# A change to a kernel

A Trainium2 kernel in raw Bass. Each change is traced through the code before it is run; then its result is given, and at the end why.

## The inputs

From the reference program:

~~~python
D_MODEL = 1024
BATCH = 1
SEQ = 512
DEPTH = 1
MEM_LEN = 256
EPS = 1e-6
POOL_WINDOWS = (2, 4, 8, 16)
POOL_GROUPS = len(POOL_WINDOWS)
POOL_GROUP_DIM = D_MODEL // 8
POOL_WIDTH = POOL_GROUPS * POOL_GROUP_DIM
MAX_WINDOW = max(POOL_WINDOWS)
SWA_HEAD_DIM = 64
SWA_HEADS = D_MODEL // SWA_HEAD_DIM
SWA_KV_HEADS = 2
SWA_GROUP = SWA_HEADS // SWA_KV_HEADS
SWA_WIDTH = SWA_HEADS * SWA_HEAD_DIM
SWA_KV_WIDTH = SWA_KV_HEADS * SWA_HEAD_DIM
WINDOW = 128
BLOCK = 128
ROPE_THETA = 10000.0
MEM_HEADS = 4
MEM_HEAD_DIM = D_MODEL // 8
MEM_WIDTH = MEM_HEADS * MEM_HEAD_DIM
N_BRANCHES = 3
IN_WIDTH = POOL_WIDTH + SWA_WIDTH + 2 * SWA_KV_WIDTH + MEM_WIDTH + N_BRANCHES * D_MODEL
PEER_HEADS = 8
N_KEYS = 128
N_EXPERTS = N_KEYS * N_KEYS
PEER_KEY_DIM = 256
PEER_HALF = PEER_KEY_DIM // 2
PEER_TOPK = 16
PEER_CHUNK = 128
NEG_INF = -1e30
kernel_name = "hybrid_pool_swa_mem_peer_block"
_drawn_inputs = setup_inputs
def setup_inputs(seed: int = 0) -> dict:
    key = jax.random.key(seed)
    ks = jax.random.split(key, 24)
    L, D = DEPTH, D_MODEL
    nrm = jax.random.normal
    x = nrm(ks[0], (BATCH, SEQ, D), jnp.float32)
    mem = nrm(ks[1], (BATCH, MEM_LEN, D), jnp.float32)
    positions = (jnp.arange(SEQ, dtype=jnp.int32)[None, :]
                 + jax.random.randint(ks[2], (BATCH, 1), 0, 1024, dtype=jnp.int32))
    return {
        "x": x,
        "mem": mem,
        "positions": positions,
        "norm1_g": 1.0 + 0.05 * nrm(ks[3], (L, D), jnp.float32),
        "mem_norm_g": 1.0 + 0.05 * nrm(ks[4], (L, D), jnp.float32),
        "w_in": nrm(ks[5], (L, D, IN_WIDTH), jnp.float32) * D ** -0.5,
        "w_pool": nrm(ks[6], (L, POOL_GROUPS, POOL_GROUP_DIM, POOL_GROUP_DIM), jnp.float32) * POOL_GROUP_DIM ** -0.5,
        "pool_scale": 1.0 + 0.1 * nrm(ks[7], (L, POOL_WIDTH), jnp.float32),
        "attn_sinks": 0.5 * nrm(ks[8], (L, SWA_HEADS), jnp.float32),
        "w_mem_kv": nrm(ks[9], (L, D, 2 * MEM_WIDTH), jnp.float32) * D ** -0.5,
        "w_branch_pool": nrm(ks[10], (L, POOL_WIDTH, D), jnp.float32) * POOL_WIDTH ** -0.5,
        "w_branch_swa": nrm(ks[11], (L, SWA_WIDTH, D), jnp.float32) * SWA_WIDTH ** -0.5,
        "w_branch_mem": nrm(ks[12], (L, MEM_WIDTH, D), jnp.float32) * MEM_WIDTH ** -0.5,
        "w_out": nrm(ks[13], (L, D, D), jnp.float32) * D ** -0.5,
        "norm2_g": 1.0 + 0.05 * nrm(ks[14], (L, D), jnp.float32),
        "peer_w_q": nrm(ks[15], (L, D, PEER_HEADS * PEER_KEY_DIM), jnp.float32) * D ** -0.5,
        "peer_sub_keys": nrm(ks[16], (L, PEER_HEADS, 2, N_KEYS, PEER_HALF), jnp.float32) * PEER_HALF ** -0.5,
        "peer_u": nrm(ks[17], (L, N_EXPERTS, D), jnp.float32) * D ** -0.5,
        "peer_v": nrm(ks[18], (L, N_EXPERTS, D), jnp.float32) * 0.5,
        "final_norm_g": 1.0 + 0.05 * nrm(ks[19], (D,), jnp.float32),
    }
def setup_inputs(seed=0):
    import zlib
    import numpy as np
    out = dict(_drawn_inputs(seed))
    spreads = {}
    factors = {'mem_norm_g': 3.722, 'attn_sinks': 8.0}
    for name, (base, spread) in spreads.items():
        noise = np.random.default_rng([zlib.crc32(name.encode()), seed]).standard_normal(out[name].shape)
        drawn = base * np.exp(spread * noise) if base else spread * noise
        out[name] = __import__('jax').numpy.asarray(drawn.astype(out[name].dtype))
    for name, factor in factors.items():
        out[name] = (out[name] * factor).astype(out[name].dtype)
    return out
~~~

## The kernel

This version passes the check below. Parts that the changes do not touch are left out, as marked.

~~~python
import math
from contextlib import ExitStack
import concourse.bass as bass
import numpy as np
from concourse import mybir
T, D, P = 512, 1024, 128
TT, KC = T // P, D // P
M = 256
MT = M // P
TD = T - P
DENSE = slice(P, T)
HEAD, WINDOW = 64, 128
# ... lines 13 to 21 left out
S_KM, S_VM, S_K, S_V, S_POOL = 0, 4, 8, 9, 10
S_Q, S_QM, S_GATE = 14, 22, 26
# ... lines 24 to 27 left out
S_U = S_PQ + 2 * PEER_H
S_EV = S_U + NI
CHUNKS = S_EV + NI
RAW = 4
Q_ORDER = [q // 2 + 4 * (q % 2) for q in range(8)]
R_KM, R_K, R_V, R_POOL, R_Q, R_QM, R_PQ, R_U = 0, 4, 5, 6, 10, 18, 22, 38
# ... lines 34 to 42 left out
QUARTERED = 28
# ... lines 44 to 66 left out
def build(nc, dram, out):
# ... lines 68 to 70 left out
    with ExitStack() as ctx:
# ... lines 72 to 90 left out
        raw = keep("raw", [RAW, D])
# ... lines 92 to 126 left out
        cosT = a("cosT", [T])
# ... lines 128 to 135 left out
        qr = a("qr", [2, T])
        swp = a("swp", [T])
        k_rot = Place(a.at)("k_rot", [T])
# ... lines 139 to 199 left out
        bank = [both01[:, 0:512], both01[:, 512:1024]]
        bank += [ctx.enter_context(nc.psum_tensor(f"bank{b}", [P, 512], f32)) for b in range(2, 8)]
        def mem_scores(u, n):
            return bank[2 + 2 * (u % 2) + n // 2][:, n % 2 * M:(n % 2 + 1) * M]
        def sem(name):
            return ctx.enter_context(nc.semaphore(name))
        raw_loaded = [sem(f"raw_loaded{i}") for i in range(RAW)]
        hi_ready, lo_ready, chunk_used = sem("hi_ready"), sem("lo_ready"), sem("chunk_used")
        value_lo_ready = sem("value_lo_ready")
        proj_read = sem("proj_read")
        mem_loaded, gains_loaded, small_loaded = sem("mem_loaded"), sem("gains_loaded"), sem("small_loaded")
        x_loaded = [sem(f"x_loaded{t}") for t in range(TT)]
        consts = sem("consts")
        pool_step, dve_step, act_step = sem("pool_step"), sem("dve_step"), sem("act_step")
        eps_set = sem("eps_set")
        std_ready = sem("std_ready")
        normed = sem("normed")
        turned = sem("turned")
        turned_hi, turned_lo = sem("turned_hi"), sem("turned_lo")
# ... lines 219 to 224 stand in the diff
        scored, score_read, capped = sem("scored"), sem("score_read"), sem("capped")
        expd, prob_ready = sem("expd"), sem("prob_ready")
        probT_done, probT_read = sem("probT_done"), sem("probT_read")
        attended = sem("attended")
        gated, branch_read = sem("gated"), sem("branch_read")
        merged, merged_hi, merged_lo = sem("merged"), sem("merged_hi"), sem("merged_lo")
        x2_ready = sem("x2_ready")
        sub_done, sub_read = sem("sub_done"), sem("sub_read")
        shifted, exp_final, retrieved = sem("shifted"), sem("exp_final"), sem("retrieved")
        spread, spread_read = sem("spread"), sem("spread_read")
        hot_ready, gate_mm, gate_read = sem("hot_ready"), sem("gate_mm"), sem("gate_read")
# ... lines 236 to 256 left out
        def _(sp):
# ... lines 258 to 260 left out
            def load(n, slot, fresh=False, value=None):
                if value is not None:
                    sp.wait_ge(value_lo_ready, value)
                elif not fresh:
                    sp.wait_ge(lo_ready, n - RAW + 1)
# ... lines 266 to 272 left out
            for n in range(2, RAW):
# ... lines 274 to 279 left out
            for dst, src in smalls:
                sp.dma_start(dst, src).then_inc(small_loaded, 16)
            first_u = S_U + AHEAD
            assert first_u % RAW == 0
            with sp.Fori(RAW, S_OUT // RAW * RAW + RAW + 1, RAW) as n0:
                for k in range(RAW):
                    load(n0 + k, k)
            sp.wait_ge(chunk_used, S_OUT)
            sp.dma_start(gain2[:, :], dram["gain2"].broadcast_to([P, D])).then_inc(gain2_loaded, 16)
            with sp.Fori(S_OUT // RAW * RAW + 2 * RAW, first_u - RAW + 1, RAW) as n0:
                for k in range(RAW):
                    load(n0 + k, k)
# ... lines 292 to 298 left out
            with sp.Fori(0, I_PLAIN // 2 - 2 + 1, 2) as j0:
                for k in range(RAW):
                    load(j0 * 2 + (first_u + k), (first_u + k) % RAW)
            def gate_block(b0, half, first=False):
                for k in range(PER):
                    at = I_PLAIN + half * PER + k
                    load(b0 * PER + (first_u + at), (first_u + at) % RAW)
# ... lines 306 to 312 left out
            with sp.Fori(2, BLOCKS - 1, 2) as b0:
# ... lines 314 to 322 left out
            def reload_g(group, slot, done=None):
                if done is not None:
# ... lines 325 to 328 left out
            for k in range(I_TAIL):
                at = I_PLAIN + I_GATES + k
                early = first_u + at - RAW + 1 - S_EV
                load(first_u + at, (first_u + at) % RAW, value=early if early > 0 else None)
# ... lines 333 to 349 left out
            def value_step(j0, k, more=True, again=True):
                if more:
                    load(j0 * 2 + (nxt + k), (nxt + k) % RAW, value=j0 * 2 + (nxt + k - RAW + 1 - S_EV))
# ... lines 353 to 360 left out
            with sp.Fori(1, NI // 16 - 1) as b0:
# ... lines 362 to 375 left out
        def _(pool):
# ... lines 377 to 386 left out
            step(pool.affine_select(out=mask[:, 0, :], in_=mask[:, 0, :], compare_op=ALU.is_ge, fill=NEG,
                                    base=-WINDOW, pattern=[[1, 2 * WINDOW]], channel_multiplier=0))
            pool.iota(iota_b[:, :], pattern=[[1, NKEYS]], base=0, channel_multiplier=0,
                      allow_small_or_imprecise_dtypes=True)
            pool.iota(grid16[:, :, :], pattern=[[1, TOPK], [0, TOPK]], base=0, channel_multiplier=0,
                      allow_small_or_imprecise_dtypes=True)
            pool.iota(rcnt[:, :, :], pattern=[[0, 4], [1, PAD]], base=1, channel_multiplier=0,
                      allow_small_or_imprecise_dtypes=True).then_inc(consts, 1)
            def low(n, k, pieces=1):
                pool.wait_ge(hi_ready, n + 1)
                for at in range(0, D, D // pieces):
                    cols = slice(at, at + D // pieces)
# ... lines 399 to 405 stand in the diff
                for k in range(RAW):
                    low(n0 + k, k)
            for n in range(S_U // RAW * RAW, S_U):
                low(n, n)
            table = dram["stream"].rearrange("n p c -> (n p) c")
            def gather(g):
                if g == 0:
                    pool.wait_ge(ids_ready, 1)
                if g >= SLOTS:
                    pool.wait_ge(dotted, g - SLOTS + 1)
                pool.indirect_dma_start(rows[:, g % SLOTS, :], None, table,
                                        bass.IndirectOffsetOnAxis(idx[:, g // HK, g % HK:g % HK + 1], 0)
                                        ).then_inc(gathered[g % SLOTS], 16)
            g = 0
            for c in range(2 * NI):
                if c < NI:
                    low(S_U + c, S_U + c)
# ... lines 423 to 426 left out
        def _(pe):
            passes = ((w_hi, 0), (w_hi, 1), (w_lo, 0))
            def chunk(n):
                pe.wait_ge(lo_ready, n + 1)
            def product(dst, slot, rhs, k0=0, k1=KC, r0=0, used=True, before=None):
                for k in range(k0, k1):
                    if before is not None:
                        before(k)
                    for wi, (w, low) in enumerate(passes):
                        last = pe.matmul(dst, w[:, slot, k * P:(k + 1) * P], rhs[low][:, r0 + k - k0, :],
                                         start=(k == k0 and wi == 0), stop=(k == k1 - 1 and wi == 2))
                if used:
                    last.then_inc(chunk_used, 1)
                return last
            def dense_product(dst, n, slot):
                pe.wait_ge(hi_ready, n + 1)
                for k in range(KC):
                    for low in range(2):
                        pe.matmul(dst, w_hi[:, slot, k * P:(k + 1) * P], hT[low][:, k, DENSE],
                                  start=(k == 0 and low == 0), stop=False)
                pe.wait_ge(lo_ready, n + 1)
                for k in range(KC):
                    last = pe.matmul(dst, w_lo[:, slot, k * P:(k + 1) * P], hT_hi[:, k, DENSE],
                                     start=False, stop=(k == KC - 1))
                last.then_inc(chunk_used, 1)
# ... lines 452 to 454 left out
            def project(n, rn, rhs, cols=T, strict=False, before=None):
                chunk(n)
                if strict:
                    pe.wait_ge(proj_read, rn)
                elif rn >= 2:
                    pe.wait_ge(proj_read, rn - 1)
                product(bank[0 if strict else rn % 2][:, 0:cols], n % 2, rhs, before=before)
# ... lines 462 to 480 left out
            def memory_keys(h):
                n = S_KM + h
                dst = bank[(R_KM + h) % 2][:, 0:M]
                pe.wait_ge(hi_ready, n + 1)
                if h >= 2:
                    pe.wait_ge(proj_read, R_KM + h - 1)
                for k in range(KC):
                    for low in range(2):
                        pe.matmul(dst, w_hi[:, n % 2, k * P:(k + 1) * P], memT[low][:, k, :],
                                  start=(k == 0 and low == 0), stop=False)
                pe.wait_ge(lo_ready, n + 1)
                for k in range(KC):
                    last = pe.matmul(dst, w_lo[:, n % 2, k * P:(k + 1) * P], memT_hi[:, k, :],
                                     start=False, stop=(k == KC - 1))
                last.then_inc(chunk_used, 1)
# ... lines 496 to 502 left out
            for q in range(4):
                pe.wait_ge(hi_ready, S_VM + q + 1)
                for low_m, w in ((0, w_hi), (1, w_hi), (0, w_lo)):
                    if w is w_lo:
                        pe.wait_ge(lo_ready, S_VM + q + 1)
                    for k in range(2):
                        for m in range(MT):
                            last = pe.matmul(bank[2 + m][:, :], memT[low_m][:, 2 * q + k, m * P:(m + 1) * P],
                                             w[:, q % 2, k * T:(k + 1) * T],
                                             start=(q == 0 and k == 0 and low_m == 0 and w is w_hi),
                                             stop=(q == 3 and k == 1 and w is w_lo))
                last.then_inc(chunk_used, 1)
                turn(xn, MT + 1, KC, 3 + q, first=True)
            turn(xn, MT + 1, KC, KC - 1, first=True)
            project(S_K, R_K, hT, before=split_ready(KC))
            project(S_V, R_V, hT)
            def turn_values():
                pe.wait_ge(proj_read, R_V + 1)
# ... lines 521 to 523 left out
            def mix(gi):
                pe.wait_ge(pooled, gi + 1)
                if gi >= 2:
                    pe.wait_ge(y_lo, gi - 1)
                pe.matmul(bank[6 + gi % 2][:, :], wpool[:, gi, :], ub[:, PAD:], start=True,
                          stop=True).then_inc(mixed, 1)
            for gi in range(4):
                project(S_POOL + gi, R_POOL + gi, hT)
                if gi == 0:
                    turn_values()
                else:
                    mix(gi - 1)
# ... lines 536 to 547 stand in the diff
                                         start=(k == 0 and wi == 0), stop=(k == KC - 1 and wi == 2))
                if k1 == KC:
                    last.then_inc(chunk_used, 1)
            def window_values(u, *query):
                kv = u % 2
                def turn_block(n):
                    pe.wait_ge(prob_ready, 4 * u + n + 1)
                    if 4 * u + n >= 2:
                        pe.wait_ge(probT_read, 4 * u + n - 1)
                    for h in range(2):
                        for half in range(n == 0, 2):
                            last = pe.transpose(bank[6 + n % 2][:, (2 * h + half) * P:(2 * h + half + 1) * P],
                                                prob[u % 2][:, n, h, half * P:(half + 1) * P], ident[:, :])
                    last.then_inc(probT_done, 1)
                def value_block(n):
                    pe.wait_ge(probT_read, 4 * u + n + 1)
                    first = int(n == 0)
                    for half in range(first, 2):
                        for h in range(2):
                            last = pe.matmul(bank[1][h * HEAD:(h + 1) * HEAD, n * P:(n + 1) * P],
                                             v_sb[:, kv, n - 1 + half, :],
                                             probT[:, n % 2, (2 * h + half) * P:(2 * h + half + 1) * P],
                                             start=(half == first), stop=(half == 1))
                    return last
                for j in range(2):
                    turn_block(2 * j)
                    turn_block(2 * j + 1)
                    query_part(*query, 4 * j, 4 * j + 4)
                    if j == 0 and u >= 1:
                        pe.wait_ge(y_lo, 4 + u)
                    value_block(2 * j)
                    last = value_block(2 * j + 1)
                last.then_inc(attended, 1)
            def memory_values(u, between):
                for j in range(2):
                    pe.wait_ge(prob_ready, 32 + 4 * u + 2 * j + 2)
                    pe.wait_ge(probT_read, 32 + 2 * u + j - 1)
                    for n in (2 * j, 2 * j + 1):
                        for half in range(2):
                            last = pe.transpose(bank[6 + j][:, (n % 2 * 2 + half) * P:(n % 2 * 2 + half + 1) * P],
                                                prob[u % 2][:, n, 0, half * P:(half + 1) * P], ident[:, :])
                    last.then_inc(probT_done, 1)
                between()
                pe.wait_ge(y_lo, 12 + u)
                for j in range(2):
                    pe.wait_ge(probT_read, 32 + 2 * u + j + 1)
                    for n in (2 * j, 2 * j + 1):
                        for half in range(2):
                            last = pe.matmul(bank[1][:, n * P:(n + 1) * P], vm[:, half, u * P:(u + 1) * P],
                                             probT[:, j, (n % 2 * 2 + half) * P:(n % 2 * 2 + half + 1) * P],
                                             start=(half == 0), stop=(half == 1))
                last.then_inc(attended, 1)
# ... lines 600 to 602 left out
            for u in range(8):
                kv = u % 2
                pe.wait_ge(rotated, 1 + u + 1)
                if u >= 1:
                    pe.wait_ge(score_read, 4 * u)
                for n in range(TT):
                    for h in range(2):
                        last = pe.matmul(bank[2 + 2 * h + n // 2][:, n % 2 * 2 * WINDOW:(n % 2 + 1) * 2 * WINDOW],
                                         qr[h * HEAD:(h + 1) * HEAD, u % 2, n * P:(n + 1) * P],
                                         kdup[h * HEAD:(h + 1) * HEAD, kv, n * P:n * P + 2 * WINDOW],
                                         start=True, stop=True)
                        if n % 2:
                            last.then_inc(scored, 1)
# ... lines 616 to 622 stand in the diff
                n = S_GATE + GATE_CHUNKS * dc + b
                chunk(c0 * GATE_CHUNKS + n)
                product(bank[GATE_BANKS[b]][:, :], n % 2, hT)
            for u in range(4):
                pe.wait_ge(proj_read, R_QM + u + 1)
                pe.wait_ge(score_read, 32 if u < 2 else 32 + 4 * (u - 1))
                for n in range(TT):
                    last = pe.matmul(mem_scores(u, n), qr[:, u % 2, n * P:(n + 1) * P], kmT[:, u, :],
                                     start=True, stop=True)
# ... lines 632 to 640 stand in the diff
                else:
                    pe.wait_ge(score_read, 44)
                    memory_values(2, lambda: branch_gate(0, 0, 1))
            memory_values(3, lambda: branch_gate(0, 0, 2))
            def branches(c0, dc, before=None):
                n = S_GATE + GATE_CHUNKS * dc + 3
                if before is None:
                    pe.wait_ge(branch_read, c0 * 3 + (3 * dc + 3))
                else:
                    before()
                chunk(c0 * GATE_CHUNKS + n)
                product(bank[5][:, :], n % 2, yT, 0, 8, 8)
# ... lines 653 to 665 left out
            with pe.Fori(2, KC - 2 + 1, 2) as c0:
                for dc in range(2):
                    gates_and_branches(c0, dc)
            def spread_sum(slot, lhs, first, before=None, order=range(TT)):
                for t in order:
                    if before is not None:
                        before(t)
                    for w, low_l in ((w_hi, 0), (w_lo, 0), (w_hi, 1)):
                        for half in range(2):
                            last = pe.matmul(bank[2 * t + half][:, :], lhs[low_l][:, t * P:(t + 1) * P],
                                             w[:, slot, half * 512:(half + 1) * 512],
                                             start=first and low_l == 0 and w is w_hi, stop=False)
                last.then_inc(chunk_used, 1)
# ... lines 679 to 688 left out
            def out_tile(k, t, fresh=False):
# ... lines 690 to 692 left out
                for w, lhs in ((w_hi, mg_hi), (w_hi, mg_lo), (w_lo, mg_hi)):
                    if fresh and w is w_lo:
                        pe.wait_ge(lo_ready, S_OUT + k + 1)
                    for half in range(2):
                        last = pe.matmul(bank[2 * t + half][:, :], lhs[:, k, t * P:(t + 1) * P],
                                         w[:, (S_OUT + k) % 2, half * 512:(half + 1) * 512],
                                         start=False, stop=(k == KC - 1 and w is w_lo))
# ... lines 700 to 706 left out
            out_tile(KC - 2, 3).then_inc(chunk_used, 1)
            out_tile(KC - 1, 3).then_inc(chunk_used, 1)
# ... lines 709 to 725 left out
            def queries(c0, dc, before=None):
                rn = R_PQ + dc
                chunk(c0 + (S_PQ + dc))
                pe.wait_ge(proj_read, c0 + (rn - 1))
                product(bank[rn % 2][:, :], (S_PQ + dc) % 2, hT, before=before)
            def sub_scores(c0, dc):
                b = dc % 2
                pe.wait_ge(proj_read, c0 + (R_PQ + dc + 1))
# ... lines 734 to 739 left out
            with pe.Fori(0, 2 * PEER_H - 3, 2) as c0:
# ... lines 741 to 746 left out
            def experts(i0, di):
                n, rn = S_U + di, R_U + di
                pe.wait_ge(proj_read, rn - 1 + i0)
                dense_product(bank[6 + rn % 2][:, 0:TD], n + i0, n % 2)
            with pe.Fori(0, I_PLAIN - I_SPREAD - 2 + 1, 2) as i0:
# ... lines 752 to 762 left out
            with pe.Fori(0, I_GATES - 2 + 1, 2) as i0:
# ... lines 764 to 775 left out
            with pe.Fori(I_PLAIN + I_GATES, NI - 1, 2) as i0:
# ... lines 777 to 784 left out
            def weigh(i0, di, first=False):
# ... lines 786 to 789 left out
                for t in range(1, TT):
                    if first and t == TT - 1:
                        pe.wait_ge(proj_read, R_U + NI)
# ... lines 793 to 799 left out
                last.then_inc(chunk_used, 1)
# ... lines 801 to 813 left out
            with pe.Fori(2, NI - 2 - 2 + 1, 2) as i0:
# ... lines 815 to 820 left out
            weigh_tile(NI - 2, 3, ready=True).then_inc(chunk_used, 1)
            weigh_tile(NI - 1, 3, ready=True).then_inc(chunk_used, 1)
        @block.scalar
        def _(act):
# ... lines 825 to 827 left out
            def split(base, loop=0):
                slot = base % RAW
                act.wait_ge(raw_loaded[slot], loop * (16 // RAW) + (base // RAW + 1) * 16)
                if base >= 2:
                    act.wait_ge(chunk_used, loop + (base - 1))
                act.activation(w_hi[:, base % 2, :], raw[:, slot, :], ACT.Copy).then_inc(hi_ready, 1)
# ... lines 834 to 844 left out
            for k in range(KC):
                act.wait_ge(turned, k + 1)
                act.activation(memT_hi[:, k, :], bank[k][:, 0:M], ACT.Copy,
                               scale=gains[:, 1, k:k + 1]).then_inc(turned_hi, 1)
            def deviation(dst, src, t, col):
                step(act.activation(dst[:, t, :], src[:, t, :], ACT.Square, accum_out=ssum[:, col:col + 1]))
                act.activation(std[:, col:col + 1], ssum[:, col:col + 1], ACT.Sqrt, scale=1.0 / D,
                               bias=eps[:, :]).then_inc(std_ready, 1)
            def turn_high(gain, base, k):
                act.wait_ge(turned, base + k + 1)
                act.activation(hT_hi[:, k, :], bank[k if gain == 2 else 4 + k % 4][:, :], ACT.Copy,
# ... lines 856 to 859 left out
            for h in range(4):
# ... lines 861 to 863 left out
                act.wait_ge(chunk_used, S_KM + h + 1)
                split(S_KM + h + 2)
                act.activation(kmT[:, h, :], bank[(R_KM + h) % 2][:, 0:M], ACT.Copy).then_inc(proj_read, 1)
                if h >= 1:
                    turn_high(0, KC, h - 1)
            for q in range(4):
                split(S_VM + q + 2)
                turn_high(0, KC, 3 + q)
            turn_high(0, KC, KC - 1)
            for m in range(MT):
                last = act.activation(vm[:, m, :], bank[2 + m][:, :], ACT.Copy)
            last.then_inc(vm_read, 1)
# ... lines 876 to 892 stand in the diff
            act.activation(vT[:, :], bank[R_V % 2][:, :], ACT.Copy).then_inc(proj_read, 1)
            def double_keys():
                act.wait_ge(rotated, 1)
                for kv in range(2):
                    for h in range(2):
                        last = act.activation(kdup[h * HEAD:(h + 1) * HEAD, kv, WINDOW:],
                                              k_rot[kv * HEAD:(kv + 1) * HEAD, :], ACT.Copy)
                last.then_inc(k_ready, 1)
            def place_values():
                act.wait_ge(v_turned, 1)
                vb = bank[5][:, :].rearrange("p (t c) -> p t c", t=TT)
                for kv in range(2):
                    last = act.activation(v_sb[:, kv, :, :], vb[:, :, kv * HEAD:(kv + 1) * HEAD], ACT.Copy)
                last.then_inc(v_ready, 1)
            def mix_high(gi):
                act.wait_ge(mixed, gi + 1)
                act.activation(yT_hi[:, gi, :], bank[6 + gi % 2][:, :], ACT.Copy,
                               scale=pscale[:, gi:gi + 1]).then_inc(y_hi, 1)
            for gi in range(4):
                split(S_POOL + gi + 2)
                if gi == 0:
                    double_keys()
                if gi == 1:
                    place_values()
# ... lines 917 to 927 stand in the diff
            def turn_probs(count, made, first_n=0):
                for n in range(first_n, count):
                    act.wait_ge(probT_done, made + n + 1)
                    first = int(made < 32 and n == 0)
                    blocks = "p (h f q) -> p h f q"
                    act.activation(probT[:, n % 2, :].rearrange(blocks, h=2, f=2)[:, :, first:, :],
                                   bank[6 + n % 2][:, :].rearrange(blocks, h=2, f=2)[:, :, first:, :],
                                   ACT.Copy).then_inc(probT_read, 1)
            def outputs_high(row, made):
                act.wait_ge(attended, made)
                act.activation(yT_hi[:, row, :], bank[1][:, :], ACT.Copy).then_inc(y_hi, 1)
            next_q(0)
            for u in range(8):
                if u >= 1:
                    turn_probs(2, 4 * (u - 1))
                split(S_Q + u + 3)
# ... lines 944 to 958 left out
            for u in range(4):
                turn_probs(2, 28 if u == 0 else 32 + 2 * (u - 1))
                split(S_Q + 8 + u + 3)
# ... lines 962 to 974 left out
            for c in range(KC):
                base = S_GATE + GATE_CHUNKS * c
                for q in range(GATE_CHUNKS):
# ... lines 978 to 983 left out
                    if q < 3:
                        act.wait_ge(chunk_used, base + q + 1)
                        act.activation(sg[:, q, :], bank[GATE_BANKS[q]][:, :], ACT.Sigmoid).then_inc(gated, 1)
                act.wait_ge(merged, c + 1)
                act.activation(mg_hi[:, c:c + 1, :], part[:, 0:1, :], ACT.Copy).then_inc(merged_hi, 1)
# ... lines 989 to 1000 left out
            with act.Fori(0, 2 * PEER_H - 4 + 1, 4) as c0:
                for dc in range(4):
                    base = S_PQ + dc
                    act.wait_ge(chunk_used, base + 1 + c0)
                    split(base + 2, loop=c0)
                    act.activation(qs[:, dc % 2, :], bank[(R_PQ + dc) % 2][:, :], ACT.Copy).then_inc(proj_read, 1)
            def gelu(i0, di, j0):
                base = S_U + di
                split(base + 2, loop=i0)
                act.wait_ge(chunk_used, base + 1 + i0)
# ... lines 1011 to 1013 left out
                act.activation(abuf[:, di % 4, :], bank[6 + (R_U + di) % 2][:, 0:TD],
                               ACT.Gelu_apprx_tanh).then_inc(proj_read, 1)
                if di % 2:
                    at = di % 4 // 2
                    act.wait_ge(proj_read, i0 + (R_U + di + 1))
# ... lines 1019 to 1023 left out
            with act.Fori(2, (I_PLAIN - 8) // 2 + 1, 2) as j0:
# ... lines 1025 to 1031 left out
            def gates_out(b0, first=False):
                for half in range(2):
                    if not first:
                        act.wait_ge(g_stored[half], b0 * (4 * 16))
                    for k in range(PER):
                        di = half * PER + k
                        gelu(b0 * (2 * PER) + I_PLAIN, di, b0 * PER + I_PLAIN // 2)
                        for b in range(2):
                            act.wait_ge(gate_mm, b0 * (4 * PER) + (2 * di + b + 1))
                            t0 = k * TOK_I + b * TOK_I // 2
                            act.activation(gstage[:, half, :, t0:t0 + TOK_I // 2].rearrange("p i t -> p t i"),
                                           bank[2 + b][:, :].rearrange("p (t i) -> p t i", i=NKEYS),
                                           ACT.Copy, scale=1.0 / GATE_SCALE).then_inc(gate_read, 1)
            gates_out(0, first=True)
            with act.Fori(1, BLOCKS // 2) as b0:
                gates_out(b0)
            def weigh_high(i0, di):
                act.wait_ge(weighted, i0 + (di + 1))
                act.activation(wT_hi[:, di % 2, :], wf[:, di % 2, :], ACT.Copy).then_inc(weighted_hi, 1)
            with act.Fori((I_PLAIN + I_GATES) // 2, (NI - 8) // 2 + 1, 2) as j0:
# ... lines 1052 to 1061 left out
            with act.Fori(0, GELU_I - 4 + 1, 4) as i0:
# ... lines 1063 to 1065 left out
            with act.Fori(GELU_I, NI - 4 - 4 + 1, 4) as i0:
# ... lines 1067 to 1081 left out
        def _(dve):
# ... lines 1083 to 1087 left out
            def normalise(dst, src, t, col):
                dve.tensor_scalar(dst[:, t, :], src[:, t, :], rstd[:, col:col + 1], None, ALU.mult).then_inc(normed, 1)
# ... lines 1090 to 1094 left out
            for k in range(KC):
                dve.wait_ge(turned_hi, k + 1)
                dve.scalar_tensor_tensor(out=memT_lo[:, k, :], in0=bank[k][:, 0:M],
                                         scalar=gains[:, 1, k:k + 1], in1=memT_hi[:, k, :].bitcast(f32),
                                         op0=ALU.mult, op1=ALU.subtract).then_inc(turned_lo, 1)
# ... lines 1100 to 1111 left out
            def turn_low(gain, base, k):
                dve.wait_ge(turned_hi, base + k + 1)
                dve.scalar_tensor_tensor(out=hT_lo[:, k, :], in0=bank[k if gain == 2 else 4 + k % 4][:, :],
                                         scalar=gains[:, gain, k:k + 1], in1=hT_hi[:, k, :].bitcast(f32),
                                         op0=ALU.mult, op1=ALU.subtract).then_inc(turned_lo, 1)
            def whole_turns(quarter):
                step(dve.tensor_scalar(turns, ang, 1.0 / two_pi, quarter, ALU.mult, ALU.add))
                step(dve.tensor_scalar(turns, turns, magic, None, ALU.add))
                step(dve.tensor_scalar(turns, turns, -magic, None, ALU.add))
            def take_turns(dst):
                step(dve.scalar_tensor_tensor(out=posf, in0=turns, scalar=-c1, in1=ang, op0=ALU.mult, op1=ALU.add))
                step(dve.scalar_tensor_tensor(out=dst[:, :], in0=turns, scalar=-c2, in1=posf, op0=ALU.mult, op1=ALU.add))
                step(dve.scalar_tensor_tensor(out=posf, in0=turns, scalar=-c3, in1=dst[:, :], op0=ALU.mult, op1=ALU.add))
            def clamp_angle(dst, quarter, made):
                step(dve.tensor_scalar(turns, posf, quarter * two_pi, limit, ALU.add, ALU.min))
                dve.tensor_scalar(dst[:, :], turns, -limit, None, ALU.max).then_inc(angles, 1)
                dve.wait_ge(angles, made)
            step(dve.tensor_copy(posf, pos_i[:, :]))
            step(dve.tensor_scalar(ang, posf, freq[:, 0:1], None, ALU.mult))
# ... lines 1131 to 1135 left out
            clamp_angle(sinT, 0.0, 1)
            turn_low(0, KC, 3)
            whole_turns(0.25)
            turn_low(0, KC, 4)
            take_turns(cosT)
            turn_low(0, KC, 5)
            clamp_angle(cosT, 0.25, 2)
            turn_low(0, KC, 6)
            turn_low(0, KC, 7)
            dve.wait_ge(consts, 2)
            for gi, w in enumerate(POOL_WINDOWS):
                last = dve.tensor_scalar(rcnt[:, gi, :], rcnt[:, gi, :], float(w), None, ALU.min)
# ... lines 1148 to 1162 stand in the diff
                    dve.wait_ge(proj_read, R_V + 1)
                if gi >= 1:
                    dve.wait_ge(pooled, gi)
                dve.tensor_copy(sA[:, PAD:], bank[(R_POOL + gi) % 2][:, :]).then_inc(proj_read, 1)
                dve.wait_ge(proj_read, R_POOL + gi + 1)
                if gi >= 1:
                    dve.wait_ge(mixed, gi)
                step(dve.tensor_scalar(ub[:, PAD:], sA[:, PAD:], -1.0, None, ALU.mult))
                src, dst = sA, sB
                for lv in range(gi + 1):
                    sh = 1 << lv
                    step(dve.tensor_tensor(dst[:, PAD:], src[:, PAD:], src[:, PAD - sh:PAD + T - sh], ALU.add))
                    src, dst = dst, src
                w = POOL_WINDOWS[gi]
                step(dve.tensor_tensor(dst[:, PAD:2 * PAD], src[:, PAD:2 * PAD], rcnt[:, gi, :], ALU.mult))
                step(dve.scalar_tensor_tensor(out=ub[:, 2 * PAD:], in0=src[:, 2 * PAD:], scalar=1.0 / w,
                                              in1=ub[:, 2 * PAD:], op0=ALU.mult, op1=ALU.add))
                dve.tensor_tensor(ub[:, PAD:2 * PAD], dst[:, PAD:2 * PAD], ub[:, PAD:2 * PAD],
                                  ALU.add).then_inc(pooled, 1)
            def mix_low(gi):
                dve.wait_ge(y_hi, gi + 1)
                dve.scalar_tensor_tensor(out=yT_lo[:, gi, :], in0=bank[6 + gi % 2][:, :],
                                         scalar=pscale[:, gi:gi + 1], in1=yT_hi[:, gi, :].bitcast(f32),
                                         op0=ALU.mult, op1=ALU.subtract).then_inc(y_lo, 1)
            for gi in range(4):
# ... lines 1188 to 1194 stand in the diff
                dve.tensor_tensor(yT_lo[:, row, :], bank[1][:, :], yT_hi[:, row, :].bitcast(f32),
# ... lines 1196 to 1202 stand in the diff
                    j, h = b // 2, b % 2
                    dve.wait_ge(scored, 4 * u + b + 1)
                    for n in (2 * j, 2 * j + 1):
                        last = dve.tensor_tensor_reduce(
                            pr[:, n, h, :], bank[2 + 2 * h + j][:, n % 2 * 2 * WINDOW:(n % 2 + 1) * 2 * WINDOW],
# ... lines 1208 to 1215 stand in the diff
                snk = sinks[:, 2 * u:2 * u + 2].unsqueeze(1).broadcast_to([P, TT, 2])
                dve.tensor_scalar(negm[:, :], mcap[:, :], -1.0, None, ALU.mult)
# ... lines 1218 to 1225 stand in the diff
                    step(dve.tensor_tensor(den[:, cols], rsum[:, cols], sexp[:, cols], ALU.add))
                    step(dve.reciprocal(rinv[:, cols], den[:, cols]))
                    for n in (2 * j, 2 * j + 1):
                        for h in range(2):
                            last = dve.tensor_scalar(pr[:, n, h, :], pr[:, n, h, :],
                                                     rinv[:, 2 * n + h:2 * n + h + 1], None, ALU.mult)
                        last.then_inc(prob_ready, 1)
            for u in range(4):
                for n in range(TT):
                    dve.wait_ge(scored, 32 + 2 * u + n // 2 + 1)
                    last = dve.reduce_max(mx[:, n:n + 1], mem_scores(u, n), AX.X)
                step(last)
                dve.wait_ge(probT_done, 28 if u == 0 else 32 + 2 * (u - 1))
                dve.tensor_scalar(negm[:, 0:TT], mx[:, 0:TT], -(P ** -0.5), None, ALU.mult).then_inc(capped, 1)
# ... lines 1240 to 1246 left out
                for n in range(TT):
                    dve.tensor_scalar(prob[u % 2][:, n, 0, :], prob[u % 2][:, n, 0, :], rinv[:, n:n + 1], None,
                                      ALU.mult).then_inc(prob_ready, 1)
# ... lines 1250 to 1253 left out
            with dve.Fori(0, KC) as c:
                step.value, step.made = c * per_turn + first_step, 0
                dve.wait_ge(gated, c * 3 + 6)
                dve.wait_ge(chunk_used, c * GATE_CHUNKS + (S_GATE + GATE_CHUNKS))
                for q, b in enumerate(BRANCH_BANKS):
                    dve.tensor_tensor(part[:, q, :], sg[:, q, :], bank[b][:, :], ALU.mult).then_inc(branch_read, 1)
# ... lines 1260 to 1268 left out
            def add_input(t):
                if t < TT - 1:
                    dve.wait_ge(summed, t + 1)
                else:
                    dve.wait_ge(chunk_used, S_PQ)
# ... lines 1274 to 1313 left out
            dve.wait_ge(proj_read, R_U)
            dve.wait_ge(gain2_loaded, 16)
            dve.tensor_tensor(both01[:, :], x2n[:, 0, :], gain2[:, :], ALU.mult)
# ... lines 1317 to 1321 left out
            def expert_dot(k0, dk):
                slot = dk % SLOTS
                dve.wait_ge(gathered[slot], k0 * (16 // SLOTS) + (dk // SLOTS + 1) * 16)
                dve.scalar_tensor_tensor(out=rows[:, slot, :], in0=rows[:, slot, :], scalar=1.0, in1=both01[:, :],
                                         op0=ALU.mult, op1=ALU.mult, accum_out=asel[:, bass.ds(k0 + dk, 1)]
                                         ).then_inc(dotted, 1)
            work, dots = -DOT_LEAD, None
            def spend(us):
                nonlocal work, dots
                if dots is not None:
# ... lines 1332 to 1358 left out
            def retrieve(t):
# ... lines 1360 to 1390 left out
                dve.tensor_tensor(pairs2, pairs2,
                                  top2[:, :, :, :].rearrange("p q n e -> p (q n) e").unsqueeze(2).broadcast_to(by_two),
                                  ALU.mult)
# ... lines 1394 to 1400 left out
                for q, dst in ((0, IF), (1, JF)):
                    dve.tensor_tensor(dst[:, t, :].rearrange("p (h k) -> p h k", k=TOPK),
# ... lines 1403 to 1406 left out
            for q, first_row in enumerate((CHUNKS * P, S_EV * P)):
                dve.tensor_scalar(first_id[:, :], IF[:, 0, :], float(P), float(first_row), ALU.mult, ALU.add)
# ... lines 1409 to 1422 left out
            dve.tensor_tensor(rows3, rows3, gsm[:, :].unsqueeze(2).broadcast_to([P, TT * PEER_H, TOPK]),
                              ALU.mult).then_inc(retrieved, 1)
# ... lines 1425 to 1431 left out
            dve.tensor_scalar(G2[:, 0, :, :], pairs(bank[4][:, 0:TD]), GATE_SCALE, None, ALU.mult)
            dve.tensor_scalar(GT[:, :], bank[4][:, 0:TD], GATE_SCALE, None, ALU.mult).then_inc(spread_read, 1)
# ... lines 1434 to 1440 left out
            def one_hots(i0, di, dot, first=False):
# ... lines 1442 to 1451 left out
                for q in range(GATE_PARTS):
                    last = dve.tensor_tensor(ohI[:, di % 2, q, :, :].rearrange(wide, e=2),
                                             hotIJ[:, di % 2, 0, :, :].rearrange(wide, e=2),
                                             over_keys(G2[:, q, toks, :]), ALU.mult)
# ... lines 1456 to 1458 left out
            with dve.Fori(SLOTS, I_GATES - SLOTS + 1, SLOTS) as i0:
# ... lines 1460 to 1463 left out
            def weigh(i0, di, first=False):
# ... lines 1465 to 1468 left out
                if not first:
                    dve.wait_ge(chunk_used, i0 + (S_EV + di - 1))
                tiles = "p (b t) -> p b t"
                dve.tensor_tensor(wf[:, di % 2, :].rearrange(tiles, b=BLOCKS),
                                  a_in[:, di % 8, :].rearrange(tiles, b=BLOCKS),
                                  g_in[:, di // GROUP, :, di % GROUP, :], ALU.mult).then_inc(weighted, 1)
                dve.wait_ge(hi_ready, i0 + (S_EV + di + 1))
                if first:
                    dve.wait_ge(chunk_used, S_EV + di - 1)
                dve.tensor_tensor(w_lo[:, di % 2, :], raw[:, (S_EV + di) % RAW, :], w_hi[:, di % 2, :].bitcast(f32),
# ... lines 1479 to 1482 left out
            def value_dot(k):
# ... lines 1484 to 1487 left out
                if k == 0:
                    last = dve.tensor_scalar(both01[:, :], rows[:, slot, :], wsel[:, 0:1], None, ALU.mult)
                else:
                    last = dve.scalar_tensor_tensor(out=both01[:, :], in0=rows[:, slot, :], scalar=wsel[:, k:k + 1],
                                                    in1=both01[:, :], op0=ALU.mult, op1=ALU.add)
                last.then_inc(dotted, 1)
            def final_sum(t):
# ... lines 1495 to 1500 left out
                else:
                    dve.wait_ge(chunk_used, CHUNKS)
# ... lines 1503 to 1506 left out
            def final_scale(t):
                dve.wait_ge(final_std, t + 1)
                step(dve.reciprocal(rstd[:, t:t + 1], std[:, t:t + 1]))
                dve.scalar_tensor_tensor(out=x_sb[:, t, :], in0=x_sb[:, t, :], scalar=rstd[:, t:t + 1],
                                         in1=gfin[:, :], op0=ALU.mult, op1=ALU.mult).then_inc(final_ready, 1)
            dots = HK - LEFT_DOTS
            for i in range(NI):
                weigh(i // 16 * 16, i % 16, first=(i < 2))
                if i == GELU_I:
                    dve.wait_ge(selected, 1)
                    step(dve.tensor_tensor(wsel[:, :], asel[:, :], FV[:, 0, :], ALU.mult))
# ... lines 1518 to 1534 left out
def layout(inputs):
# ... lines 1536 to 1539 left out
    k0 = q0 + swa_w
    v0 = k0 + kv_w
# ... lines 1542 to 1549 left out
    chunks.append(cols(w_in, slice(k0, k0 + P)))
# ... lines 1551 to 1599 left out
~~~

## The check

Each version is built for the chip and then run in the instruction-level simulator with its race detector on. The run must end, and the outputs must be finite and agree with the reference within bounds. A version can fail by a data race, a semaphore race, a deadlock, NaN or inf, wrong values, a read of memory that it has not written, or a refusal by the build. The simulator fills memory that was never written with NaN and refuses most reads of bytes that still belong to an earlier tile. The race detector takes semaphore waits and drains, with what follows from them, as order. Queue order serves between TensorE's matmuls and transposes, except in the row-tile case below; on another engine it does not order a compute instruction's write after an earlier compute instruction's read, whatever the distance. It also counts as data races, when nothing orders them, two engines on one PSUM bank and 32-partition quadrant, reads included; two matmuls from different row tiles of one tiling mode into one bank and quadrant; and two Pool instructions in which different Q7 cores both read or both write the same 16 partitions, the cores being counted from each operand's start partition. A wait on an engine's compute instruction covers its earlier compute instructions. Most reads of SBUF or PSUM bytes last written under another tensor's name are refused, padding included.

## Change 1, to the kernel above

~~~diff
--- before.py
+++ after.py
@@ -219,6 +219,7 @@
         vm_read = sem("vm_read")
         angles, sines = sem("angles"), sem("sines")
         swapped, rotated = sem("swapped"), sem("rotated")
+        cosined = sem("cosined")
         k_ready, v_ready, v_turned = sem("k_ready"), sem("v_ready"), sem("v_turned")
         pooled, mixed = sem("pooled"), sem("mixed")
         y_hi, y_lo = sem("y_hi"), sem("y_lo")
@@ -399,7 +400,24 @@
                     last = pool.tensor_tensor(w_lo[:, k % 2, cols], raw[:, k % RAW, cols],
                                               w_hi[:, k % 2, cols].bitcast(f32), ALU.subtract)
                 last.then_inc(lo_ready, 1)
-            with pool.Fori(0, QUARTERED - RAW + 1, RAW) as n0:
+            with pool.Fori(0, S_Q + 2 - RAW + 1, RAW) as n0:
+                for k in range(RAW):
+                    low(n0 + k, k, pieces=4)
+            def swap_query(q):
+                pool.wait_ge(proj_read, R_Q + q + 1)
+                pool.wait_ge(rotated, 1 + q)
+                pool.wait_ge(lo_ready, S_Q + (max(q, 1) + 2))
+                for qd in range(4):
+                    last = pool.tensor_copy(swp[32 * qd:32 * qd + 32, :],
+                                            qr[32 * (qd ^ 1):32 * (qd ^ 1) + 32, q % 2, :])
+                last.then_inc(swapped, 1)
+                pool.wait_ge(swapped, 1 + q + 1)
+            low(S_Q + 2, S_Q + 2, pieces=4)
+            swap_query(0)
+            for q in range(1, 8):
+                swap_query(q)
+                low(S_Q + q + 2, S_Q + q + 2, pieces=4)
+            with pool.Fori(S_Q + 10, QUARTERED - RAW + 1, RAW) as n0:
                 for k in range(RAW):
                     low(n0 + k, k, pieces=4)
             with pool.Fori(QUARTERED, S_U // RAW * RAW - RAW + 1, RAW) as n0:
@@ -536,12 +554,10 @@
             for u in range(2):
                 project(S_Q + u, R_Q + u, hT)
             mix(3)
-            def query_part(n, rn, swaps, k0, k1):
+            def query_part(n, rn, k0, k1):
                 if k0 == 0:
                     chunk(n)
                     pe.wait_ge(proj_read, rn)
-                    if swaps is not None:
-                        pe.wait_ge(swapped, swaps)
                 for k in range(k0, k1):
                     for wi, (w, low) in enumerate(passes):
                         last = pe.matmul(bank[0][:, :], w[:, n % 2, k * P:(k + 1) * P], hT[low][:, k, :],
@@ -616,7 +632,7 @@
                 if u == 1:
                     pe.wait_ge(y_lo, 4)
                 if u >= 1:
-                    window_values(u - 1, S_Q + u + 2, R_Q + u + 2, 1 + u + 2 if u < 7 else None)
+                    window_values(u - 1, S_Q + u + 2, R_Q + u + 2)
                 else:
                     project(S_Q + u + 2, R_Q + u + 2, hT)
             def branch_gate(c0, dc, b):
@@ -632,9 +648,9 @@
                     if n % 2:
                         last.then_inc(scored, 1)
                 if u == 0:
-                    window_values(7, S_QM + 2, R_QM + 2, None)
+                    window_values(7, S_QM + 2, R_QM + 2)
                 elif u == 1:
-                    memory_values(0, lambda: query_part(S_QM + 3, R_QM + 3, None, 0, KC))
+                    memory_values(0, lambda: query_part(S_QM + 3, R_QM + 3, 0, KC))
                 elif u == 2:
                     pe.wait_ge(proj_read, R_QM + 4)
                     memory_values(1, lambda: branch_gate(0, 0, 0))
@@ -876,17 +892,21 @@
             act.wait_ge(angles, 2)
             act.activation(cosT[:, :], cosT[:, :], ACT.Sin).then_inc(sines, 1)
             act.activation(sinT[:, :], sinT[:, :], ACT.Sin, scale=freq[:, 1:2]).then_inc(sines, 1)
-            def swap(j, rn, n):
-                act.wait_ge(chunk_used, n + 1)
-                if j >= 1:
-                    act.wait_ge(rotated, j)
-                b = rn % 2 if j < 3 else 0
+            def swap_keys():
+                act.wait_ge(chunk_used, S_K + 1)
                 for qd in range(4):
                     last = act.activation(swp[32 * qd:32 * qd + 32, :],
-                                          bank[b][32 * (qd ^ 1):32 * (qd ^ 1) + 32, :], ACT.Copy)
+                                          bank[R_K % 2][32 * (qd ^ 1):32 * (qd ^ 1) + 32, :], ACT.Copy)
                 last.then_inc(swapped, 1)
+            def take_query(q):
+                act.wait_ge(chunk_used, S_Q + q + 1)
+                act.wait_ge(proj_read, R_Q + q)
+                if q >= 2:
+                    act.wait_ge(scored, 4 * (q - 1))
+                act.activation(qr[:, q % 2, :], bank[(R_Q + q) % 2 if q < 2 else 0][:, :],
+                               ACT.Copy).then_inc(proj_read, 1)
             split(S_K + 2)
-            swap(0, R_K, S_K)
+            swap_keys()
             split(S_V + 2)
             act.wait_ge(chunk_used, S_V + 1)
             act.wait_ge(proj_read, R_K + 1)
@@ -917,11 +937,11 @@
                 if gi >= 1:
                     mix_high(gi - 1)
             split(S_Q + 2)
-            swap(1, R_Q, S_Q)
+            take_query(0)
             mix_high(3)
             def next_q(n):
                 if n + 1 < 8:
-                    swap(2 + n, R_Q + n + 1, S_Q + n + 1)
+                    take_query(n + 1)
                 else:
                     act.wait_ge(chunk_used, S_Q + n + 2)
                     act.activation(qr[:, (n + 1) % 2, :], bank[0][:, :], ACT.Copy).then_inc(proj_read, 1)
@@ -1148,15 +1168,21 @@
             step(last)
             step(dve.reciprocal(rcnt[:, :, :], rcnt[:, :, :]))
             dve.wait_ge(sines, 2)
-            def rotate_bank(j, rn, dst):
-                dve.wait_ge(swapped, j + 1)
-                dve.tensor_tensor(dst, bank[rn % 2 if j < 3 else 0][:, :], cosT[:, :], ALU.mult).then_inc(proj_read, 1)
-            def rotate(j, rn, dst, bank_done=False):
-                if not bank_done:
-                    rotate_bank(j, rn, dst)
+            def turn_by_sines(dst):
                 step(dve.tensor_tensor(swp[:, :], swp[:, :], sinT[:, :], ALU.mult))
                 dve.tensor_tensor(dst, dst, swp[:, :], ALU.add).then_inc(rotated, 1)
-            rotate(0, R_K, k_rot[:, :])
+            def rotate_keys():
+                dve.wait_ge(swapped, 1)
+                dve.tensor_tensor(k_rot[:, :], bank[R_K % 2][:, :], cosT[:, :], ALU.mult).then_inc(proj_read, 1)
+                dve.wait_ge(proj_read, R_K + 1)
+                turn_by_sines(k_rot[:, :])
+            def rotate_query(q):
+                dve.wait_ge(swapped, 1 + q + 1)
+                dst = qr[:, q % 2, :]
+                dve.tensor_tensor(dst, dst, cosT[:, :], ALU.mult).then_inc(cosined, 1)
+                dve.wait_ge(cosined, q + 1)
+                turn_by_sines(dst)
+            rotate_keys()
             def window(gi):
                 dve.wait_ge(chunk_used, S_POOL + gi + 1)
                 if gi == 0:
@@ -1188,7 +1214,7 @@
                 window(gi)
                 if gi >= 1:
                     mix_low(gi - 1)
-            rotate(1, R_Q, qr[:, 0, :])
+            rotate_query(0)
             mix_low(3)
             def outputs_low(row, made):
                 dve.wait_ge(y_hi, made)
@@ -1196,7 +1222,6 @@
                                   ALU.subtract).then_inc(y_lo, 1)
             for u in range(8):
                 pr = prob[u % 2]
-                turned_q = (2 + u, R_Q + u + 1, qr[:, (u + 1) % 2, :])
                 if u >= 2:
                     dve.wait_ge(probT_done, 4 * (u - 1))
                 for b in range(4):
@@ -1208,8 +1233,6 @@
                             mask[:, min(n, 1), :], HEAD ** -0.5, sinks[:, 2 * u + h:2 * u + h + 1], ALU.add, ALU.max,
                             mcap[:, 2 * n + h:2 * n + h + 1])
                     last.then_inc(score_read, 1)
-                    if b == 0 and u < 7:
-                        rotate_bank(*turned_q)
                     if b == 1 and u >= 2:
                         outputs_low(8 + u - 2, 4 + u - 1)
                 dve.wait_ge(score_read, 4 * (u + 1))
@@ -1218,8 +1241,7 @@
                 dve.tensor_tensor(sdiff[:, :].rearrange("p (n h) -> p n h", h=2), snk,
                                   mcap[:, :].rearrange("p (n h) -> p n h", h=2), ALU.subtract).then_inc(capped, 1)
                 if u < 7:
-                    dve.wait_ge(proj_read, R_Q + u + 2)
-                    rotate(*turned_q, bank_done=True)
+                    rotate_query(u + 1)
                 for j in range(2):
                     cols = slice(4 * j, 4 * j + 4)
                     dve.wait_ge(expd, 2 * u + j + 1)
~~~

### Trace

1. The diff's hunks in order:
   - A new semaphore `cosined`.
   - Pool: the quartered loop of `low` is cut into 0..15, single `low(16)`..`low(23)`, and 24..27. Between them `swap_query(0..7)` copies `qr` quadrants into `swp`.
   - PE: `query_part` loses its `swapped` wait and its argument. Three callers are altered to match.
   - ACT: `swap` becomes `swap_keys` (bank 0 to `swp`) and `take_query` (bank to `qr`, increments `proj_read`). The calls follow in three places.
   - DVE: `rotate_bank`/`rotate` become `turn_by_sines`, `rotate_keys` and `rotate_query`. The early `rotate_bank` at `b == 0` is gone, and `rotate_query(u + 1)` follows `capped`.

2. Pool coverage of chunks. `Fori(0, 13, 4)` runs n0 = 0, 4, 8, 12, so chunks 0..15. Then come `low(16)`, `swap_query(0)`, and for q = 1..7 `swap_query(q)` with `low(16+q)`, so 17..23. `Fori(24, 25, 4)` has one trip, 24..27, and the next loop begins at `QUARTERED` = 28. No chunk is skipped or repeated. Slots: `low(17, 17)` uses `w_lo` slot 1 and raw slot 1, and 24 % 4 = 0 keeps k aligned.

3. Can two Pool instructions touch the same 16 partitions from different cores? A copy starting at partition 32 counts its cores from there, while `low` spans all 128, so an overlap would count as a race.
   - Before the copies stands `pool.wait_ge(lo_ready, S_Q + (max(q, 1) + 2))`. For q = 0 it is 17, reached by `low(16)`. For q = 1 it is 17 again, with no `low` since. For q = 2 it is 18 (`low(17)`), and for q = 7 it is 23 (`low(22)`). Each names exactly the last preceding `low`.
   - After them stands `wait_ge(swapped, 1 + q + 1)`: keys give 1, query 0 gives 2, query 7 gives 9. The next `low` or copy cannot start sooner.
   - Among the four copies, writes go to 0, 32, 64, 96 and reads come from 32, 0, 96, 64: disjoint blocks on both sides.

   The Trainium skill's GPSIMD page says consecutive Pool instructions are no barrier between Q7 cores. These two waits supply that barrier.

4. Are the copies legal? Both operands are SBUF and cover 32 partitions from quadrant starts. Pool could not read the banks, since the PSUM page gives GpSimd no access, but `take_query` moves the query into SBUF first. The sources are `qr[..., q % 2, :]`, written under that name.

5. `proj_read` counts. ACT's four `kmT` reads make 4, `rotate_keys` makes 5, `vT` 6 (after waiting for 5), and windows 0..3 on DVE 7..10. `take_query(0)` waits for `R_Q + 0` = 10 and makes 11. `take_query(1)` waits for 11 and makes 12. `take_query(7)` waits for 17 and makes 18 = `R_QM`. The increment moved from DVE to ACT, and the explicit wait fixes the order against DVE's window increments. DVE's own wait for 5 in `rotate_keys` can only be completed by its own increment, as ACT's next needs 5 first. No semaphore race appears.

6. Banks. Query 0 is projected to bank 0 (10 % 2) and query 1 to bank 1; later queries use bank 0.
   - Project of `R_Q+2` waits for `proj_read` 11, which is `take_query(0)`'s read.
   - `query_part(17, 13)` waits for 13, which is `take_query(2)`'s read.
   - The removed `swapped` wait guarded ACT's swaps out of the bank, and the one remaining reader increments `proj_read`.
   - Bank 1 is next written by `value_block(0)`, after `query_part`'s wait for 13, which covers `take_query(1)` at 12.

   No bank is shared by two engines at once on the printed lines.

7. `qr` hazards. `take_query(2)` overwrites slot 0 and waits for `scored` 4, all four increments of u = 0. For q = 7 it waits for 24, through u = 5, the user of that slot. PE scored only after `rotated` u + 2, so DVE's and Pool's uses of the slot are also past. Pool reads after `proj_read` q + 11. DVE multiplies by cosine only after `swapped` q + 2, so the write follows Pool's read. `cosined` q + 1 then orders the multiply before the final add. The memory query at n = 7 writes slot 0 after `chunk_used` 23; chunk 22 is used by PE after the u = 6 scores, so that write is ordered too.

8. `swp` hazards. ACT writes it for the keys and DVE finishes with `rotated` 1. Pool's `swap_query(0)` waits for 1, and `swap_query(q)` for 1 + q, the count after query q − 1. DVE's sine multiply follows `swapped`, and `step` separates it from the add. Sign and quadrant exchange are as before, so the value is the same apart from a possible rounding into `qr`'s dtype, whose declaration helper is left out. `qr` already held the products, so only a small extra rounding could arise.

9. Does the chain deadlock? First trip: `low(16)` needs `split(16)`, which ACT issues before `take_query(0)`. That needs chunk 14, and `swap_query(0)` and `rotate_query(0)` follow; PE's u = 0 wait for `rotated` 2 is met.
   - PE's project of chunk 16 needs `lo_ready` 17, already issued before the swap.
   - At u = 1 PE needs `rotated` 3: DVE's `rotate_query(1)` after `capped` 1, Pool's `swap_query(1)`, ACT's `take_query(1)` before the u loop. Then chunk 17 needs `low(17)` after that swap, with `split(17)` at the head of ACT's u = 0.

10. Middle trip: `swap_query(4)` follows `low(19)`, which needs `split(19)`, at the head of ACT's u = 2, and `chunk_used` 18. Chunk 17 was used at PE's u = 1. Query 4's projection, chunk 18, falls at PE's u = 2. `take_query(4)` needs `scored` 12, but its `chunk_used` 19 already comes after those scores. SP's load of chunk 23 needs `low(19)`, which depends on nothing later.
    Last trip: chunk 23 at PE's u = 7 needs `low(23)` after `swap_query(7)`, and PE has already passed `rotated` 9. Lines 944 to 958, with the later `next_q` calls, are left out; the new waits are no later than the old swap's `chunk_used` in the same place. The cycle search finds none.

11. DVE's moved reads: dropping `wait_ge(proj_read, R_Q + u + 2)` loses only the order of its own product, replaced by `cosined`. PE's score wait on `rotated` still covers both. `swapped` gains a second incrementing engine, but Pool's first increment follows `rotated` 1, which followed the ACT increment.

12. Forecast: no fault is found. The riskiest new access is the cross-quadrant Pool copy beside full-width `low` work, closed by the `lo_ready` and `swapped` waits that name exactly the neighbouring instructions. The version is expected to pass, with residual doubt over the hidden `next_q` calls and dtypes.

Verdict before the run: it passes the check (chance of passing: 86 in 100).

### Result

The version passed the check. It also gave the right result on a Trainium2 chip.

## Why change 1 passed

A near version failed with a data race:

~~~text
RaceCondition: Serialization hazard (Pool instruction with Q7 core 2 reading SBUF partitions 32-47 then Pool instruction with Q7 core 0 reading SBUF partitions 32-47): the earlier instruction is Pool instruction #84 and engine Pool is only synchronized with Pool instructions through #76 when the current instruction issues; two Q7 cores both reading, or both writing, the same 16 SBUF partitions at the same time can corrupt data and hang the Pool engine (seen on trn2 hardware). Make the Pool engine wait for the earlier instruction's completion before it issues the current one.
Earlier instruction:
[cut]
~~~

From that version to this one:

~~~diff
--- before.py
+++ after.py
@@ -407,8 +407,10 @@
                 pool.wait_ge(proj_read, R_Q + q + 1)
                 pool.wait_ge(rotated, 1 + q)
+                pool.wait_ge(lo_ready, S_Q + (max(q, 1) + 2))
                 for qd in range(4):
                     last = pool.tensor_copy(swp[32 * qd:32 * qd + 32, :],
                                             qr[32 * (qd ^ 1):32 * (qd ^ 1) + 32, q % 2, :])
                 last.then_inc(swapped, 1)
+                pool.wait_ge(swapped, 1 + q + 1)
             low(S_Q + 2, S_Q + 2, pieces=4)
             swap_query(0)
~~~

The delicate place is the Pool queue, where `swap_query` puts copies starting at partitions 32, 64 and 96 among full-width `low` work.

The message states the rule: two Q7 cores both reading, or both writing, the same 16 partitions at once is a hazard, real on trn2. The GPSIMD page adds that consecutive Pool instructions are no barrier between cores.

In the message core 2 reads 32-47 first. That fits an operand starting at partition 0, as in `low`. Then core 0 reads 32-47, which fits the copy with `qd` = 0, whose source starts at 32. The likely pair is therefore a preceding `low` subtract and that copy; Pool was synchronised only through #76 while the earlier instruction is #84.

`pool.wait_ge(lo_ready, S_Q + (max(q, 1) + 2))` closes it. It asks for 17, 17, 18 up to 23, each the count of the last `low` before the copies. `pool.wait_ge(swapped, 1 + q + 1)` closes the opposite direction, copies before the next `low`. The near run stopped at its first fault, so that wait alone is not run.

Elsewhere, `cosined`, the explicit `proj_read` waits, Pool's wait on `rotated` and ACT's wait on `scored` replace the removed orders.

The trace in hindsight. Step 3 decided it: it named the overlap of copies and `low` on different cores, and both waits that close it, before the near version's message was known. The recounts hold: `proj_read` runs from 11 to 18 over the eight queries, `swapped` reaches 9 and the waits on `lo_ready` reach 23. Step 10 rested on left-out lines for the later `next_q` calls, and step 8 on the unseen dtype of `qr`. The passing run settles that there is no deadlock and that any extra rounding stays within the check's bounds.

To carry over. When Pool copies that start at a nonzero partition are put among full-width Pool instructions, check for a completion wait on the Pool queue both before and after them, with the count of the nearest neighbour.
